# A change to a kernel

A Trainium2 kernel in Tile for eight cores. Each change is traced through the code before it is run; then its result is given, and at the end why.

## The inputs

From the reference program:

~~~python
D_MODEL = 2048
BATCH = 1
SEQ = 256
DEPTH = 1
MEM_LEN = 256
HEAD_DIM = 128
H_HGRN = 6
H_FOX = 6
H_MEM = 4
W_HGRN = H_HGRN * HEAD_DIM
W_FOX = H_FOX * HEAD_DIM
W_MEM = H_MEM * HEAD_DIM
D_FF = 128 * ((8 * D_MODEL // 3 + 127) // 128)
CHUNK = 64
Q_BLOCK = 128
N_BRANCH = 3
EPS = 1e-6
IN_SIZES = (W_HGRN, W_HGRN, W_HGRN, W_HGRN,
            W_FOX, W_FOX, W_FOX, H_FOX,
            W_MEM)
IN_COLS = sum(IN_SIZES)
IN_SPLITS = tuple(int(s) for s in np.cumsum(IN_SIZES)[:-1])
kernel_name = "hybrid_hgrn2_fox_mem_macaron"
_drawn_inputs = setup_float32
def setup_float32(seed: int = 0) -> dict:
    key = jax.random.key(0)
    ks = jax.random.split(key, 32)
    L = DEPTH
    def dense(k, fan_in, fan_out):
        return jax.random.normal(k, (L, fan_in, fan_out), jnp.float32) * fan_in ** -0.5
    def gain(k, n):
        return 1.0 + 0.05 * jax.random.normal(k, (L, n), jnp.float32)
    return {
        "x": jax.random.normal(ks[0], (BATCH, SEQ, D_MODEL), jnp.float32),
        "mem": jax.random.normal(ks[1], (BATCH, MEM_LEN, D_MODEL), jnp.float32),
        "ffn1_pre": gain(ks[2], D_MODEL),
        "ffn1_post": gain(ks[3], D_MODEL),
        "ffn1_wg": dense(ks[4], D_MODEL, D_FF),
        "ffn1_wu": dense(ks[5], D_MODEL, D_FF),
        "ffn1_wd": dense(ks[6], D_FF, D_MODEL),
        "mix_pre": gain(ks[7], D_MODEL),
        "mix_post": gain(ks[8], D_MODEL),
        "mem_norm": gain(ks[9], D_MODEL),
        "w_in": dense(ks[10], D_MODEL, IN_COLS),
        "hgrn_lb": 0.1 * jax.random.normal(ks[11], (DEPTH + 1, W_HGRN), jnp.float32),
        "hgrn_gnorm": gain(ks[12], W_HGRN),
        "fox_fb": 1.0 + 0.1 * jax.random.normal(ks[13], (L, H_FOX), jnp.float32),
        "w_mem_kv": dense(ks[14], D_MODEL, 2 * W_MEM),
        "w_hgrn_out": dense(ks[15], W_HGRN, D_MODEL),
        "w_fox_out": dense(ks[16], W_FOX, D_MODEL),
        "w_mem_out": dense(ks[17], W_MEM, D_MODEL),
        "w_gate": dense(ks[18], D_MODEL, N_BRANCH * D_MODEL),
        "w_o": dense(ks[19], D_MODEL, D_MODEL),
        "ffn2_pre": gain(ks[20], D_MODEL),
        "ffn2_post": gain(ks[21], D_MODEL),
        "ffn2_wg": dense(ks[22], D_MODEL, D_FF),
        "ffn2_wu": dense(ks[23], D_MODEL, D_FF),
        "ffn2_wd": dense(ks[24], D_FF, D_MODEL),
    }
def setup_float32(seed=0):
    import zlib
    import numpy as np
    out = dict(_drawn_inputs(seed))
    spreads = {}
    factors = {'mem_norm': 8.0, 'hgrn_lb': 64.0, 'fox_fb': 192.768, 'ffn2_post': 3.498, 'hgrn_gnorm': 8.0}
    for name, (base, spread) in spreads.items():
        noise = np.random.default_rng([zlib.crc32(name.encode()), seed]).standard_normal(out[name].shape)
        drawn = base * np.exp(spread * noise) if base else spread * noise
        out[name] = __import__('jax').numpy.asarray(drawn.astype(out[name].dtype))
    for name, factor in factors.items():
        out[name] = (out[name] * factor).astype(out[name].dtype)
    return out
def setup_inputs():
    return {k: jnp.asarray(v).astype(jnp.bfloat16) for k, v in setup_float32(0).items()}
~~~

## The kernel

This version passes the check below. Parts that the changes do not touch are left out, as marked.

~~~python
from concourse import mybir
import concourse.bass as bass
F32 = mybir.dt.float32
BF16 = mybir.dt.bfloat16
I32 = mybir.dt.int32
U8 = mybir.dt.uint8
ALU = mybir.AluOpType
ACT = mybir.ActivationFunctionType
AX = mybir.AxisListType
ENG = mybir.EngineType
M8 = ("core_a", "core_b", "hbm")
D = 2048
KT = 16
FF = 688
GROUPS = [list(range(8))]
EPS = 1e-6
SCALE = 128 ** -0.5
BLK = 16
NBLK = 128 // BLK
E80 = 5.540622384393510e34
def input_shard_spec():
    col = (None, None, M8)
    row = (None, M8, None)
    return {
        "ffn1_wg": col, "ffn1_wu": col, "ffn1_wd": row,
        "ffn2_wg": col, "ffn2_wu": col, "ffn2_wd": row,
        "w_hgrn_out": col, "w_fox_out": col, "w_mem_out": col,
        "w_o": row, "w_mem_kv": col, "mem": row,
    }
def kernel(tc, ins, outs):
    nc = tc.nc
    out = outs[0]
    V, S, PE, G, SP = nc.vector, nc.scalar, nc.tensor, nc.gpsimd, nc.sync
    NOSYNC = mybir.DependencyInfo(mybir.DependencyClass.NoSync, mybir.DependencyReason.DATA)
    SYNC = mybir.DependencyInfo(mybir.DependencyClass.Sync, mybir.DependencyReason.DATA)
    with tc.sbuf_pool(name="cst", bufs=1) as cst, \
            tc.sbuf_pool(name="wts", bufs=1) as wts, \
            tc.sbuf_pool(name="act", bufs=1) as act, \
            tc.sbuf_pool(name="tmp", bufs=1) as tmp, \
            tc.psum_pool(name="ps", bufs=8) as psp:
        def bank(name):
            return psp.tile([128, 512], F32, name=name, tag="bank")
        def bankb(name):
            return psp.tile([128, 1024], BF16, name=name, tag="bank")
        loads = []
        def load(o, i, depth=3, **kw):
            ins_ = SP.dma_start(out=o, in_=i, **kw)
            if len(loads) >= depth:
                tc.add_manual_dep(ins_.ins, loads[-depth].ins.name, SYNC, reason="limit outstanding loads")
            loads.append(ins_)
        xin = [act.tile([128, D], BF16, name=f"xin{h}", tag=f"part{h}") for h in range(2)]
        for c in range(2):
            SP.dma_start(out=xin[0][:, c * 1024:(c + 1) * 1024], in_=ins["x"][0, 0:128, c * 1024:(c + 1) * 1024])
        vec0 = cst.tile([16, 128], BF16, name="vec0")
        S.dma_start(out=vec0[:], in_=ins["ffn1_pre"][0, :].rearrange("(k p) -> k p", p=128))
        vecs = cst.tile([80, 128], BF16, name="vecs")
        vec_names = ["ffn1_post", "mix_pre", "mix_post", "ffn2_pre", "ffn2_post"]
        for i, n in enumerate(vec_names):
            S.dma_start(out=vecs[i * 16:(i + 1) * 16, :], in_=ins[n][0, :].rearrange("(k p) -> k p", p=128))
        def ffn_srcs(n):
            return (ins[f"ffn{n}_wg"][0, :, :].rearrange("(k p) c -> p k c", p=128),
                    ins[f"ffn{n}_wu"][0, :, :].rearrange("(k p) c -> p k c", p=128),
                    ins[f"ffn{n}_wd"][0, :, :])
        def load_gu(n, kk0, kk1, gt, ut):
            wg, wu, _ = ffn_srcs(n)
            for kk in range(kk0, kk1):
                a = wts.tile([128, 2, FF], BF16, name=f"wg{n}_{kk}", tag=f"wg{kk}")
                b = wts.tile([128, 2, FF], BF16, name=f"wu{n}_{kk}", tag=f"wu{kk}")
                if n == 1:
                    load(a[:], wg[:, 2 * kk:2 * kk + 2, :], 6)
                    load(b[:], wu[:, 2 * kk:2 * kk + 2, :], 6)
                else:
                    for q in range(2):
                        load(a[:, q, :], wg[:, 2 * kk + q, :], 4)
                        load(b[:, q, :], wu[:, 2 * kk + q, :], 4)
                gt.append(a)
                ut.append(b)
        def load_wd(n):
            wd = ffn_srcs(n)[2]
            ts = []
            for c in range(4):
                a = wts.tile([128, 6, 512], BF16, name=f"wd{n}_{c}", tag=f"wd{c}")
                cs = slice(c * 512, (c + 1) * 512)
                if n == 1:
                    load(a[:, 0:3, :], wd[0:384, cs].rearrange("(k p) c -> p k c", p=128), 6)
                    load(a[:, 3:5, :], wd[384:640, cs].rearrange("(k p) c -> p k c", p=128), 6)
                else:
                    for q0, q1 in ((0, 2), (2, 4), (4, 5)):
                        load(a[:, q0:q1, :], wd[q0 * 128:q1 * 128, cs].rearrange("(k p) c -> p k c", p=128), 4)
                load(a[0:48, 5, :], wd[640:688, cs], 6 if n == 1 else 4)
                ts.append(a)
            return ts
        gt1, ut1 = [], []
# ... lines 94 to 98 left out
        xs_in = act.tile([32, D], BF16, name="xs_in", tag="part1")
        mem_in = act.tile([128, 512], BF16, name="mem_in", tag="ipr0", padded_shape=[128, 1040])
        mem_g = act.tile([128, 512], BF16, name="mem_g", tag="ipr1", padded_shape=[128, 1040])
# ... lines 102 to 104 left out
        dyn = cst.tile([16, 128], BF16, name="dyn")
# ... lines 106 to 109 left out
        fb1 = cst.tile([128, 1], BF16, name="fb1")
# ... lines 111 to 114 left out
        wkv = wts.tile([128, 4, 4, 128], BF16, name="wkv")
# ... lines 116 to 121 left out
        for q in range(8):
            t = wts.tile([128, 2, 768], BF16, name=f"win{q}")
            for e in range(2):
                load(t[:, e, :], wsrc[:, q * 2 + e, :], 5)
            win.append(t)
        wgt = wts.tile([128, KT, 3, 256], BF16, name="wgate")
        for q in range(0, KT, 2):
# ... lines 129 to 132 left out
        wot = wts.tile([128, KT, 256], BF16, name="wout")
        k0 = 0
        for n, nk in (("w_hgrn_out", 6), ("w_fox_out", 6), ("w_mem_out", 4)):
            osrc = ins[n][0, :, :].rearrange("(k p) c -> p k c", p=128)
            for q in range(0, nk, 2):
                load(wot[:, k0 + q:k0 + q + 2, :], osrc[:, q:q + 2, :], 5)
            wout.append(wot[:, k0:k0 + nk, :])
            k0 += nk
        wo = wts.tile([128, 2, D], BF16, name="wo")
# ... lines 142 to 144 left out
        memall = [wts.tile([128, 8, 128], BF16, name=f"memall{j}", tag=f"wg{j}", padded_shape=[128, 8, 172]) for j in range(4)]
        mixAB = wts.tile([128, 1536], F32, name="mixAB", tag="wd0")
        mixCE = wts.tile([128, 1536], F32, name="mixCE", tag="wd2")
        mixDF = wts.tile([128, 3072], BF16, name="mixDF", tag="wd3")
        kvt = wts.tile([128, 3072], BF16, name="kvt", tag="wd1")
# ... lines 150 to 152 left out
        mixM = wts.tile([128, 2 * FF], BF16, name="mixM", tag="wg4")
        kvall = kvt[:, 0:2048].rearrange("p (r c) -> p r c", r=8)
        mixG = kvt[:, 2048:2816]
        ident = cst.tile([128, 128], BF16, name="ident")
        G.memset(ident[:], 0.0)
        G.affine_select(out=ident[:], in_=ident[:], compare_op=ALU.not_equal, fill=1.0, base=0,
                        pattern=[[-1, 128]], channel_multiplier=1)
        ones_b = cst.tile([128, 128], BF16, name="ones_b")
        G.memset(ones_b[:], 1.0)
        ones_f = cst.tile([128, 128], F32, name="ones_f")
        G.memset(ones_f[:], 1.0)
        tri_le = cst.tile([128, 128], F32, name="tri_le")
        G.affine_select(out=tri_le[:], in_=ones_f[:], compare_op=ALU.is_ge, fill=0.0, base=0,
                        pattern=[[1, 128]], channel_multiplier=-1)
        ngt = cst.tile([128, 128], F32, name="ngt")
        G.memset(ngt[:], -1.0)
        G.affine_select(out=ngt[:], in_=ngt[:], compare_op=ALU.is_gt, fill=0.0, base=0,
                        pattern=[[-1, 128]], channel_multiplier=1)
        maskneg = cst.tile([128, 128], BF16, name="maskneg")
        G.memset(maskneg[:], 0.0)
        G.affine_select(out=maskneg[:], in_=maskneg[:], compare_op=ALU.is_ge, fill=-1e30, base=0,
                        pattern=[[-1, 128]], channel_multiplier=1)
        mask01 = cst.tile([128, 128], U8, name="mask01")
        b4 = cst.tile([128, 128], F32, name="b4")
        G.affine_select(out=b4[:], in_=ones_f[:], compare_op=ALU.is_ge, fill=0.0, base=0,
                        pattern=[[-4, 32], [0, 4]], channel_multiplier=1)
        G.affine_select(out=b4[:], in_=b4[:], compare_op=ALU.is_ge, fill=0.0, base=3,
                        pattern=[[4, 32], [0, 4]], channel_multiplier=-1)
        eps_t = cst.tile([128, 1], F32, name="eps_t")
        G.memset(eps_t[:], EPS)
        sTs = act.tile([128, 128], BF16, name="sT")
        G.memset(sTs[:], 0.0)
        blk = [None, None]
        pid_v = V.partition_id()
        md = V.snap((pid_v + 2) % 4)
        V.tensor_copy(mask01[:], tri_le[:])
        sel = cst.tile([128, 32], BF16, name="sel")
        V.memset(sel[:], 0.0)
        b32s = cst.tile([128, 32], F32, name="b32s")
        b32 = cst.tile([128, 4, 32], F32, name="b32")
        V.tensor_reduce(out=b32s[:], in_=ident[:].rearrange("p (g t) -> p t g", t=32), axis=AX.X, op=ALU.add)
        V.tensor_copy(b32[:], b32s[:].unsqueeze(1).to_broadcast([128, 4, 32]))
        with nc.allow_low_precision("0/1 selection matrix"):
            V.tensor_reduce(out=sel[:, 0:16], in_=ident[:].rearrange("p (r t) -> p t r", t=16), axis=AX.X, op=ALU.add)
        def rsqrt(y, v, shape, nm):
            a = tmp.tile(shape, F32, name=f"rs_a{nm}", tag=f"rs_a{shape[1]}", bufs=2)
            yi = tmp.tile(shape, I32, name=f"rs_i{nm}", tag=f"rs_i{shape[1]}", bufs=2)
            V.tensor_single_scalar(yi[:], v.bitcast(I32), 1, op=ALU.logical_shift_right)
            V.tensor_scalar(y.bitcast(I32), yi[:], -1.0, float(0x5F3759DF), op0=ALU.mult, op1=ALU.add)
            for _ in range(2):
                V.scalar_tensor_tensor(out=a[:], in0=y, scalar=-0.5, in1=y, op0=ALU.mult, op1=ALU.mult)
                V.tensor_tensor(a[:], a[:], v, op=ALU.mult)
                V.scalar_tensor_tensor(out=y, in0=a[:], scalar=1.5, in1=y, op0=ALU.add, op1=ALU.mult)
        last_exp = {}
        def rstd_of(ss, rows, scale, nm, how):
            n = ss.shape[-1]
            y = act.tile([rows, n], F32, name=f"rstd{nm}") if n == 1 else tmp.tile([rows, n], F32, name=f"cy{nm}", tag="cy", bufs=2)
            if how == "act":
                v = tmp.tile([rows, n], F32, name=f"v{nm}", tag=f"rv{n}_{rows}", bufs=2)
                S.activation(v[:], ss, ACT.Ln, scale=scale, bias=eps_t[0:rows, :])
                last_exp[nm] = S.activation(y[:], v[:], ACT.Exp, scale=-0.5)
            else:
                v = tmp.tile([rows, n], F32, name=f"v{nm}", tag=f"rv{n}_{rows}", bufs=2)
                V.tensor_scalar(v[:], ss, scale, EPS, op0=ALU.mult, op1=ALU.add)
                rsqrt(y[:], v[:], [rows, n], nm)
            return y
        GPACK = [(0, 0, 0, 512), (0, 1, 512, 176), (1, 1, 0, 336), (1, 2, 336, 352)]
        BOFF = {(0, 0): 0, (0, 512): 0, (1, 0): 176, (1, 336): 0}
        st_ = {}
        last_silu = []
        last_hh = []
        def act_set(name, after=None):
            i = S.preload_act_table_set(name)
            if after is not None:
                tc.add_manual_dep(i.ins, after.ins.name, NOSYNC, reason="table switch after the last use of the old set")
            return i
        def gu_banks(n, h):
            return [bank(f"gu{n}{h}{i}") for i in range(3)]
        def gu_mm(banks, getu, w, k0, k1):
            for k in range(k0, k1):
                lhs = getu(k)
                for (which, b, c0, wd) in GPACK:
                    src = w[which][k // 2]
                    o = BOFF[(which, c0)]
                    PE.matmul(banks[b][:, o:o + wd], lhs, src[:, k % 2, c0:c0 + wd],
                              start=(k == 0 and o == 0), stop=(k == KT - 1), skip_group_check=True)
        def gu_act(n, h, banks, rstd):
            s = tmp.tile([128, FF], F32, name=f"s{n}{h}", tag="silu", padded_shape=[128, 768], bufs=2)
            hh = tmp.tile([128, FF], BF16, name=f"hh{n}{h}", tag="hh", bufs=2)
            S.activation(s[:, 0:512], banks[0][:], ACT.Silu, scale=rstd[:])
            last_silu.append(S.activation(s[:, 512:688], banks[1][:, 0:176], ACT.Silu, scale=rstd[:]))
            for c0, c1, ap in ((0, 336, banks[1][:, 176:512]), (336, 688, banks[2][:, 0:352])):
                last_hh.append(V.scalar_tensor_tensor(out=hh[:, c0:c1], in0=ap, scalar=rstd[:], in1=s[:, c0:c1],
                                                      op0=ALU.mult, op1=ALU.mult))
            return hh
        def gu_T(n, h, hh):
            tp = bankb(f"ht{n}{h}")
            for j in range(6):
                w_ = 128 if j < 5 else 48
                PE.transpose(tp[0:w_, j * 128:(j + 1) * 128], hh[:, j * 128:j * 128 + w_], ident[:])
            hT = tmp.tile([128, 6, 128], BF16, name=f"hT{n}{h}", tag="hT", bufs=2)
            V.tensor_copy(hT[:, 0:3, :], tp[:, 0:384].rearrange("p (j t) -> p j t", j=3))
            S.copy(hT[:, 3:5, :], tp[:, 384:640].rearrange("p (j t) -> p j t", j=2))
            S.copy(hT[0:48, 5, :], tp[0:48, 640:768])
            return hT
        def evac(dst, src, i):
            if i % 2 == 0:
                S.copy(dst, src)
            else:
                V.tensor_copy(dst, src)
        def down(n, h, hT, w, part):
            wd = w[2]
            for c in range(4):
                ps = bank(f"dn{n}{h}{c}")
                for j in range(6):
                    kp = 128 if j < 5 else 48
                    PE.matmul(ps[:], hT[0:kp, j, :], wd[c][0:kp, j, :],
                              start=(j == 0), stop=(j == 5))
                    if j == 2:
                        yield
                S.copy(part[:, c * 512:c * 512 + 256], ps[:, 0:256])
                V.tensor_copy(part[:, c * 512 + 256:(c + 1) * 512], ps[:, 256:512])
                if c % 2 == 1:
                    rs_send(f"f{n}", h, part, c // 2)
                yield
        def new_part(nm, h):
            return act.tile([128, D], BF16, name=f"part{nm}{h}", tag=f"part{h}")
        def bt(ap):
            return ap.unsqueeze(2).to_broadcast([128, 16, 16])
        def bk(ap):
            return ap.unsqueeze(1).to_broadcast([128, 16, 16])
        def rs_send(st, h, part, half):
            key = ("recv", st, h)
            if half == 0:
                st_[key] = act.tile([128, D], BF16, name=f"recv{st}{h}", tag=f"recv{h}", padded_shape=[128, 3072])
            recv = st_[key][:, half * 1024:(half + 1) * 1024]
            with tc.collective(replica_groups=GROUPS, shared_outs=[recv], sems=1, stream=f"s{h}{half}") as cc:
                inc = cc.remote_dma_broadcast_einops(recv, part[:, half * 1024:(half + 1) * 1024], remote_sem=cc.sems[0],
                                                     rearrange="R (S t) c -> S (R t) c")
                cc.wait_inc(cc.sems[0], inc, acquire=[recv])
        def rs_norm(st, h, xs, post, pre, how):
            nm = f"{st}{h}"
            recv = st_["recv", st, h]
            ps = bank(f"rs{nm}")
            for k in range(KT):
                PE.matmul(ps[:, k * 16:(k + 1) * 16], recv[:, k * 128:(k + 1) * 128], sel[:, 0:16], start=True, stop=True)
            hs = ps[:, 0:256].rearrange("p (k t) -> p k t", k=16)
            sq = tmp.tile([128, 16, 16], BF16, name=f"sq{nm}", tag="sq", bufs=2)
            S.activation(sq[:], hs, ACT.Square)
            hg = tmp.tile([128, 16, 16], F32, name=f"hg{nm}", tag="hg")
            V.tensor_tensor(hg[:], hs, bt(halfg[post]), op=ALU.mult)
            yield
            cs = bank(f"cs{nm}")
            for k in range(KT):
                PE.matmul(cs[:, 0:16], ones_b[:], sq[:, k, :], start=(k == 0), stop=(k == KT - 1))
            y = rstd_of(cs[:, 0:16], 128, 1.0 / D, f"a{nm}", how)
            V.tensor_tensor(hg[:], hg[:], bk(y[:]), op=ALU.mult)
            x1 = act.tile([128, 16, 16], F32, name=f"x1{nm}", tag=f"xres{h}", bufs=2)
            V.tensor_tensor(x1[:], hg[:], xs, op=ALU.add)
            ust = act.tile([128, 16, 17], BF16, name=f"us{nm}", tag=f"us{h}")
            us = ust[:, :, 0:16].rearrange("p t k -> p k t")
            sq2 = tmp.tile([128, 16, 16], F32, name=f"sqb{nm}", tag="sq2")
            S.activation(sq2[:], x1[:], ACT.Square)
            V.tensor_tensor(us, x1[:], bt(gv[pre]), op=ALU.mult)
            with nc.allow_low_precision("per-partition partial sums of squares"):
                V.tensor_reduce(out=ust[:, :, 16:17], in_=sq2[:].rearrange("p k t -> p t k"), axis=AX.X, op=ALU.add)
            uall = act.tile([128, 8, 16, 17], BF16, name=f"u{nm}", tag=f"u{h}")
            with tc.collective(replica_groups=GROUPS, shared_outs=[uall[:]], sems=1, stream=f"s{h}") as cc:
                inc = cc.remote_dma_broadcast_einops(uall[:], ust[:], remote_sem=cc.sems[0],
                                                     repeat="R p t k -> S p R t k")
                cc.wait_inc(cc.sems[0], inc, acquire=[uall[:]])
            uf = uall[:].rearrange("p r t k -> p (r t) k")
            st_[st, h] = (x1[:], (lambda k: uf[:, :, k]), uf)
        def token_rstd(st, h, how):
            uf = st_[st, h][2]
            ps = bank(f"tr{st}{h}")
            PE.matmul(ps[:, 0:1], uf[:, :, 16], ones_b[:, 0:1], start=True, stop=True)
            return rstd_of(ps[:, 0:1], 128, 1.0 / D, f"t{st}{h}", how)
        def run(gen):
            for _ in gen:
                pass
        def sigm(dst, src, nm, n, scale=-1.0):
            e = tmp.tile([128, n], F32, name=f"e{nm}", tag="silu" if n == 512 else f"sg{n}", bufs=2 if n == 512 else 1,
                         padded_shape=[128, 768 if n == 512 else n])
            S.activation(e[:], src, ACT.Exp, scale=scale)
            V.tensor_scalar(e[:], e[:], 1e38, 1.0, op0=ALU.min, op1=ALU.add)
            S.activation(e[:], e[:], ACT.Ln)
            S.activation(dst, e[:], ACT.Exp, scale=-1.0)
        def ip_start(h):
            r = token_rstd("f1", h, "act")
            nr = act.tile([128, 1], F32, name=f"nr{h}")
            V.tensor_scalar(nr[:], r[:], -1.0, None, op0=ALU.mult)
            st_["r", h], st_["nr", h] = r, nr
            st_["ip", h] = (bank(f"ipa{h}"), bank(f"ipb{h}"))
        def ip_mm(h, k0, k1):
            a, b = st_["ip", h]
            getu = st_["f1", h][1]
            for k in range(k0, k1):
                u = getu(k)
                w = win[k // 2]
                PE.matmul(a[:], u, w[:, k % 2, 0:512], start=(k == 0), stop=(k == KT - 1))
                PE.matmul(b[:, 0:256], u, w[:, k % 2, 512:768], start=(k == 0), stop=(k == KT - 1))
        def ip_send(h):
            a, b = st_["ip", h]
            r = st_["r", h]
            blk[h] = act.tile([128, 8, 130], BF16, name=f"blk{h}", tag=f"blk{h}")
            V.memset(blk[h][:, 0:8, 128:130], 0.0)
            V.memset(blk[h][:, 6:8, 0:128], 0.0)
            S.activation(blk[h][:, 0:4, 0:128], a[:].rearrange("p (s c) -> p s c", s=4), ACT.Copy, scale=r[:])
            V.tensor_scalar(blk[h][:, 4:6, 0:128], b[:, 0:256].rearrange("p (s c) -> p s c", s=2), r[:], None, op0=ALU.mult)
            V.tensor_scalar(blk[h][:, 0:6, 128:129], a[:, 250:256].unsqueeze(2), r[:], None, op0=ALU.mult)
            ipr = act.tile([128, 8, 130], BF16, name=f"ipr{h}", tag=f"ipr{h}")
            with tc.collective(replica_groups=GROUPS, shared_outs=[ipr[:]], sems=1, stream=f"s{h}") as cc:
                inc = cc.remote_dma_broadcast_einops(ipr[:], blk[h][:], remote_sem=cc.sems[0],
                                                     rearrange="R p S c -> S p R c")
                cc.wait_inc(cc.sems[0], inc, acquire=[ipr[:]])
            st_["ipr", h] = ipr
        def gates(h):
            g1 = bank(f"g1{h}")
            g2 = bank(f"g2{h}")
            getu = st_["f1", h][1]
            for k in range(KT):
                u = getu(k)
                for b in range(3):
                    dst = g1[:, b * 256:(b + 1) * 256] if b < 2 else g2[:, 0:256]
                    PE.matmul(dst, u, wgt[:, k, b, :], start=(k == 0 and b != 1), stop=(k == KT - 1), skip_group_check=True)
                if k % 2 == 1 and k < KT - 1:
                    yield
            nr = st_["nr", h]
            sg = act.tile([128, 3, 256], BF16, name=f"sg{h}", tag=f"sg{h}")
            sigm(sg[:, 0:2, :].rearrange("p a b -> p (a b)"), g1[:], f"g1{h}", 512, nr[:])
            sigm(sg[:, 2, :], g2[:, 0:256], f"g2{h}", 256, nr[:])
            st_["sg", h] = sg
            yield
        def mem_prep():
            ss = tmp.tile([128, 1], F32, name="mss")
            junk = act.tile([128, 512], BF16, name="mjunk", tag="blk0", padded_shape=[128, 1040])
            S.activation(junk[:], mem_in[:], ACT.Square, accum_out=ss[:])
            st_["mss"] = ss
        def mem_prep2():
            ps = bank("mss")
            PE.matmul(ps[:, 0:1], b4[:], st_["mss"][:], start=True, stop=True)
            y = rstd_of(ps[:, 0:1], 128, 1.0 / D, "mem", "dve")
            V.scalar_tensor_tensor(out=mem_in[:], in0=mem_in[:], scalar=y[:], in1=mem_g[:], op0=ALU.mult, op1=ALU.mult)
        def mem_T():
            ps = bankb("memT")
            mv_ = mem_in[:].rearrange("t (p j) -> t p j", j=4)
            for j in range(4):
                PE.transpose(ps[:, j * 128:(j + 1) * 128], mv_[:, :, j], ident[:])
            ms = mixM[:, 0:512]
            V.tensor_copy(ms, ps[:, 0:512])
            outs_ = [m[:] for m in memall]
            with tc.collective(replica_groups=GROUPS, shared_outs=outs_, sems=1, stream="m") as cc:
                inc = 0
                for j in range(4):
                    inc += cc.remote_dma_broadcast_einops(memall[j][:], ms[:, j * 128:(j + 1) * 128], remote_sem=cc.sems[0],
                                                          repeat="R p x -> S p R x")
                cc.wait_inc(cc.sems[0], inc, acquire=outs_)
        def mem_kv():
            ps = bank("kv")
            for k in range(KT):
                q, j = k // 4, k % 4
                PE.matmul(ps[:, 0:256], wkv[:, q, j, :], memall[j][:].rearrange("p r (t q) -> p r t q", q=4)[:, :, :, q], start=(k == 0), stop=(k == KT - 1))
            kvs = mixM[:, 512:768]
            V.tensor_copy(kvs, ps[:, 0:256])
            with tc.collective(replica_groups=GROUPS, shared_outs=[kvall[:]], sems=1, stream="m") as cc:
                inc = cc.remote_dma_broadcast_einops(kvall[:], kvs, remote_sem=cc.sems[0], repeat="R p c -> S p R c")
                cc.wait_inc(cc.sems[0], inc, acquire=[kvall[:]])
            yield
            yield
            mk = mixG[:, 256:512]
            mvT = mixG[:, 512:768]
            V.tensor_copy(mk.unsqueeze(1), kvall[:, bass.ds(md, 1), :])
            V.tensor_copy(mvT.unsqueeze(1), kvall[:, bass.ds(md + 4, 1), :])
            tp = bankb("mvt")
            for i in range(2):
                PE.transpose(tp[:, i * 128:(i + 1) * 128], mvT[:, i * 128:(i + 1) * 128], ident[:])
            mv = mixG[:, 0:256]
            V.tensor_copy(mv, tp[:, 0:256])
            st_["mkv"] = (mk, mv)
            yield
        def softmax(ps, n, nm):
            w = n * 128
            nm_ = tmp.tile([128, 1], F32, name=f"nm{nm}", tag="smx", bufs=2)
            V.tensor_reduce(out=nm_[:], in_=ps[:, 0:w], axis=AX.X, op=ALU.max, negate=True)
            j = 256 if nm[0] == "f" else 0
            p = mixE[:, j:j + 256]
            rs_ = tmp.tile([128, 1], F32, name=f"rsum{nm}", tag="smr", bufs=2)
            S.activation(p[:, 0:w], ps[:, 0:w], ACT.Exp, bias=nm_[:], accum_out=rs_[:])
            V.reciprocal(rs_[:], rs_[:])
            pb = mixF[:, j:j + 256]
            V.tensor_scalar(pb[:, 0:w], p[:, 0:w], rs_[:], None, op0=ALU.mult)
            return pb
        def heads(h):
            ipr = st_["ipr", h]
            oT = act.tile([128, 3, 128], BF16, name=f"oT{h}")
            v, hog, fv = ipr[:, 2, 0:128], ipr[:, 3, 0:128], ipr[:, 6, 0:128]
            tp = bankb(f"hT{h}")
            for i, r in enumerate((0, 1, 5, 4, 7)):
                PE.transpose(tp[:, i * 128:(i + 1) * 128], ipr[:, r, 0:128], ident[:])
            sg = mixA[:, 256:512]
            sigm(sg[:], tp[:, 0:256], f"hs{h}", 256)
            fqm = mixF[:, 1024:1280]
            V.tensor_scalar(fqm[:], tp[:, 384:640], SCALE, None, op0=ALU.mult)
            fkT = act.tile([128, 128], BF16, name=f"fkT{h}")
# ... lines 458 to 465 left out
            V.tensor_tensor_scan(bc[:], ones_f[:], lg[:], 0.0, op0=ALU.mult, op1=ALU.add)
            ff = ipr[:, 7, 128:129]
            x = tmp.tile([128, 4], F32, name=f"ffx{h}", tag="ffx", bufs=2)
            V.tensor_scalar(x[:, 0:1], ff, fb[:], None, op0=ALU.add)
# ... lines 470 to 473 left out
            nlfb = act.tile([128, 128], F32, name=f"nlfb{h}")
# ... lines 475 to 480 left out
            for o, i0, w, ke in ((0, 0, 64, mixA), (256, 4, 128, mixB)):
                kes.append((ke[:, 0:4 * w].rearrange("p (i s) -> p i s", s=w), i0, w))
                khs.append(khb[:, o:o + 4 * w].rearrange("p (i s) -> p i s", s=w))
            qe = mixC[:, 256:384]
            V.tensor_tensor(qe[:].rearrange("p (i l) -> p i l", l=BLK), bcr, mid.to_broadcast([128, NBLK, BLK]), op=ALU.subtract)
# ... lines 486 to 491 left out
            mk, mv = st_["mkv"]
            psm = bank(f"ms{h}")
            PE.matmul(psm[:, 0:256], fqm[:, 128:256], mk, start=True, stop=True)
            pbm = softmax(psm, 2, f"m{h}")
            psf = bank(f"fs{h}")
            n = h + 1
            for b in range(n):
                o = psf[:, b * 128:(b + 1) * 128]
                fk_, _, nl_ = st_["fox", b]
                PE.matmul(o, fqm[:, 0:128], fk_[:], start=(b == 0), stop=False, skip_group_check=True)
                PE.matmul(o, nl_[:], tri_le[:] if b == h else ngt[:], start=False, stop=(b != h), skip_group_check=True)
                if b == h:
                    PE.matmul(o, ident[:], maskneg[:], start=False, stop=True, skip_group_check=True)
            pbf = softmax(psf, n, f"f{h}")
            qh = mixD[:, 768:896]
# ... lines 507 to 512 left out
            for i in range(NBLK):
                kh_ = khs[i // 4][:, i % 4, :]
                w = 64 if i < 4 else 128
                PE.matmul(sps[0:w, i * BLK:(i + 1) * BLK], kh_, qh[:, i * BLK:(i + 1) * BLK], start=True, stop=True)
            V.copy_predicated(sTs[0:64, 0:64], mask01[0:64, 0:64], sps[0:64, 0:64])
            V.copy_predicated(sTs[:, 64:128], mask01[:, 64:128], sps[:, 64:128])
# ... lines 519 to 528 left out
            if h == 1:
# ... lines 530 to 532 left out
                V.tensor_tensor(qbb[:], qb[:], qT[:], op=ALU.mult)
            else:
                kend = mixC[:, 384:512]
                S.activation(kend[:], bc[:], ACT.Exp, scale=-1.0, bias=bc[:, 127:128])
# ... lines 537 to 542 left out
            ops = bank(f"ho{h}")
            PE.matmul(ops[:, 0:128], sTs[:], v, start=True, stop=(h == 0))
            if h == 1:
                PE.matmul(ops[:, 0:128], qbb[:], st_["S"][:], start=False, stop=True)
            ss = tmp.tile([128, 2], F32, name=f"hss{h}", tag="hss", bufs=2)
            junk = tmp.tile([128, 128], BF16, name=f"hjunk{h}", tag="hjunk")
# ... lines 549 to 554 left out
            for i in range(2):
                PE.matmul(pom[:, 0:128], mv[:, i * 128:(i + 1) * 128], pTm[:, i, :], start=(i == 0), stop=(i == 1))
            S.copy(oT[:, 2, :], pom[:, 0:128])
            pof = bank(f"fo{h}")
            for i in range(n):
                PE.matmul(pof[:, 0:128], st_["fox", i][1], pTf[:, i, :], start=(i == 0), stop=(i == n - 1))
            S.copy(oT[:, 1, :], pof[:, 0:128])
            if h == 0:
                tp = bankb("kebt")
                PE.transpose(tp[:, 0:128], keb[:], ident[:])
                kebT = mixD[:, 1024:1152]
                V.tensor_copy(kebT[:], tp[:, 0:128])
            yield
            tp = bankb(f"hot{h}")
            PE.transpose(tp[:, 0:128], og[:], ident[:])
            V.tensor_scalar(oT[:, 0, :], tp[:, 0:128], gn, None, op0=ALU.mult)
            oall = act.tile([128, 8, 3, 128], BF16, name=f"oall{h}", tag=f"recv{h}")
            with tc.collective(replica_groups=GROUPS, shared_outs=[oall[:]], sems=1, stream=f"s{h}") as cc:
                inc = cc.remote_dma_broadcast_einops(oall[:], oT[:], remote_sem=cc.sems[0], repeat="R p j t -> S p R j t")
                cc.wait_inc(cc.sems[0], inc, acquire=[oall[:]])
            st_["oall", h] = oall
            if h == 0:
                sp = bank("state")
                PE.matmul(sp[:, 0:128], kebT[:], v, start=True, stop=True)
                S_ = act.tile([128, 128], BF16, name="S_")
                V.tensor_copy(S_[:], sp[:, 0:128])
                st_["S"] = S_
            yield
        def outproj(h):
            oall, sg = st_["oall", h], st_["sg", h]
            y1 = bank(f"y1{h}")
            y2 = bank(f"y2{h}")
            for b, nk in ((0, 6), (1, 6), (2, 4)):
                dst = y1[:, b * 256:(b + 1) * 256] if b < 2 else y2[:, 0:256]
                for k in range(nk):
                    src = oall[:, k if b < 2 else 2 + k, b, :]
                    PE.matmul(dst, src, wout[b][:, k, :], start=(k == 0 and b != 1), stop=(k == nk - 1), skip_group_check=True)
            m = tmp.tile([128, 3, 256], BF16, name=f"mg{h}", tag="silu", padded_shape=[128, 6, 256], bufs=2)
            V.tensor_tensor(m[:, 0:2, :], y1[:].rearrange("p (a b) -> p a b", a=2), sg[:, 0:2, :], op=ALU.mult)
# ... lines 594 to 596 left out
            for j in range(2):
                for b in range(3):
                    PE.matmul(tp[:, j * 128:(j + 1) * 128], m[:, b, j * 128:(j + 1) * 128], ident[:],
                              start=(j == 0 and b == 0), stop=(b == 2), skip_group_check=True)
            mT = tmp.tile([128, 2, 128], BF16, name=f"mT{h}", tag="mT")
            V.tensor_copy(mT[:], tp[:, 0:256].rearrange("p (j t) -> p j t", j=2))
            yield
            part = new_part("m", h)
            for c in range(4):
                ps = bank(f"wo{h}{c}")
                for j in range(2):
                    PE.matmul(ps[:], mT[:, j, :], wo[:, j, c * 512:(c + 1) * 512], start=(j == 0), stop=(j == 1))
                S.copy(part[:, c * 512:c * 512 + 256], ps[:, 0:256])
                V.tensor_copy(part[:, c * 512 + 256:(c + 1) * 512], ps[:, 256:512])
                if c % 2 == 1:
                    rs_send("m", h, part, c // 2)
            yield
        def finish_prep(h):
            x1b = tmp.tile([128, 16, 16], BF16, name=f"x1b{h}", tag="sq", bufs=2)
            V.tensor_copy(x1b[:], st_["m", h][0])
            ps = bank(f"xr{h}")
            V.memset(ps[:], 0.0)
            for k in range(KT):
                g, kk = k // 4, k % 4
                PE.matmul(ps[32 * g:32 * g + 16, kk * 128:(kk + 1) * 128], x1b[:, k, :], ident[:], start=True, stop=True)
            xf = act.tile([128, 1040], BF16, name=f"xf{h}", tag=f"ipr{h}")
            V.tensor_copy(xf[:, 0:512], ps[:])
            st_["xf", h] = xf
        def finish(h):
            recv = st_["recv", "f2", h]
            xf = st_["xf", h]
            fo = xf[:, 512:1024]
            ps = bank(f"fs{h}")
            for g in range(4):
                PE.matmul(ps[32 * g:32 * g + 32, :], sel[:], recv[:, g * 512:(g + 1) * 512], start=True, stop=True)
            ss = tmp.tile([128, 1], F32, name=f"fss{h}", tag="fss", bufs=2)
            junk = tmp.tile([128, 512], BF16, name=f"fjunk{h}", tag="silu", padded_shape=[128, 1536], bufs=2)
            S.activation(junk[:, 0:512], ps[:], ACT.Square, accum_out=ss[:])
            t = act.tile([128, 520], F32, name=f"ft{h}", tag=f"blk{h}")
            V.tensor_tensor(t[:, 0:512], ps[:], st_["gp"][:], op=ALU.mult)
            yield
            cs = bank(f"fc{h}")
            PE.matmul(cs[:, 0:1], b32[:].rearrange("p g t -> p (g t)"), ss[:], start=True, stop=True)
            y = rstd_of(cs[:, 0:1], 128, 1.0 / D, f"fin{h}", "act")
            V.scalar_tensor_tensor(out=fo, in0=t[:, 0:512], scalar=y[:], in1=xf[:, 0:512], op0=ALU.mult, op1=ALU.add)
            fin = act.tile([128, D], BF16, name=f"outt{h}", tag=f"part{h}")
            pieces = [fin[:, g * 512:(g + 1) * 512] for g in range(4)]
            with tc.collective(replica_groups=GROUPS, shared_outs=pieces, sems=4, stream=f"s{h}") as cc:
                incs = [cc.remote_dma_broadcast_einops(pieces[g], fo[32 * g:32 * g + 16, :], remote_sem=cc.sems[g],
                                                       repeat="R t c -> S (R t) c") for g in range(4)]
                for g in range(4):
                    cc.wait_inc(cc.sems[g], incs[g], acquire=[pieces[g]])
            for g in range(4):
                (SP if g % 2 == 0 else S).dma_start(out=out[0, h * 128:(h + 1) * 128, g * 512:(g + 1) * 512], in_=pieces[g])
        class Fill:
            def __init__(self):
                self.q = []
            def add(self, *gens):
                self.q.extend(gens)
            def run(self, n=10 ** 6):
                while n > 0 and self.q:
                    try:
                        next(self.q[0])
                        n -= 1
                    except StopIteration:
                        self.q.pop(0)
        with tc.manual_schedule(engines={ENG.PE, ENG.Pool}):
            vt = cst.tile([128, 96], F32, name="vt")
            gv = {n: vt[:, i * 16:(i + 1) * 16] for i, n in enumerate(vec_names)}
            gv["ffn1_pre"] = vt[:, 80:96]
            act_set("silu_and_others")
            xT, rstd0 = [], []
            def x_T(h, c):
                ps = bankb(f"tp{h}{c}")
                for k in range(8):
                    kk = c * 8 + k
                    PE.transpose(ps[:, k * 128:(k + 1) * 128], xin[h][:, kk * 128:(kk + 1) * 128], ident[:])
                return ps
            def x_evac(h, c, ps):
                return V.tensor_tensor(xT[h][:, c * 8:(c + 1) * 8, :], ps[:].rearrange("p (k t) -> p k t", k=8),
                                gv["ffn1_pre"][:, c * 8:(c + 1) * 8].unsqueeze(2).to_broadcast([128, 8, 128]), op=ALU.mult)
            for h in range(2):
                xT.append(act.tile([128, KT, 128], BF16, name=f"xT{h}", tag=f"u{h}", padded_shape=[128, 17, 128]))
# ... lines 680 to 684 left out
            def getx(h):
                return lambda k: xT[h][:, k, :]
# ... lines 687 to 695 left out
            for n in ("ffn1_post", "ffn2_post"):
                t = cst.tile([128, 16], F32, name=f"half_{n}")
# ... lines 698 to 700 left out
            for h in range(2):
                ss = tmp.tile([128, 1], F32, name=f"ss{h}", tag="rr_ss", bufs=2)
                junk = act.tile([128, D], BF16, name=f"xjunk{h}", tag=f"recv{h}", padded_shape=[128, 3072])
                S.activation(junk[:], xin[h][:], ACT.Square, accum_out=ss[:])
                with tc.issue_after(last_evac.ins):
                    rstd0.append(rstd_of(ss[:], 128, 1.0 / D, f"x{h}", "dve"))
            with tc.issue_after(last_evac.ins):
                mem_prep()
            gu_mm(b1, getx(1), w1, 0, 4)
# ... lines 710 to 731 left out
            for h in range(2):
                t = act.tile([128, 16, 16], F32, name=f"xs{h}", tag=f"xres{h}", bufs=2)
                V.tensor_copy(t[:], xsp[:, 0:512].rearrange("p (k h t) -> p k h t", k=16, h=2)[:, :, h, :])
                xs.append(t[:])
            parts[1] = new_part("f1", 1)
            d1 = down(1, 1, hT1, w1, parts[1])
# ... lines 738 to 748 left out
            dt = cst.tile([128, 4], F32, name="dt")
            V.tensor_copy(dt[:], dps[:, 0:4])
            lb = cst.tile([128, 4], F32, name="lb")
            lbx = cst.tile([128, 5], F32, name="lbx")
# ... lines 753 to 762 left out
            fb = cst.tile([128, 1], F32, name="fb")
# ... lines 764 to 809 left out
            gp = act.tile([128, 512], BF16, name="gp", tag="sg0", padded_shape=[128, 768])
# ... lines 811 to 835 left out
            hh1 = gu_act(2, 1, b1, rt1)
            with tc.issue_after(last_hh[-1].ins):
                V.tensor_scalar(gp[:], gp[:], 0.5, None, op0=ALU.mult)
            act_set("natural_log_exp_and_others", last_silu[-1])
            parts = [new_part("f2", 0), new_part("f2", 1)]
            run(down(2, 0, hT0, w2, parts[0]))
            hT1 = gu_T(2, 1, hh1)
            d1 = down(2, 1, hT1, w2, parts[1])
            finish_prep(0)
            next(d1)
            next(d1)
            finish_prep(1)
            next(d1)
            next(d1)
            f0 = finish(0)
            next(f0)
            next(d1)
            run(f0)
            run(d1)
            run(finish(1))
~~~

## The check

Each version is built for the chip and then run in the instruction-level simulator with its race detector on. The run must end, and the outputs must be finite and agree with the reference within bounds. A version can fail by a data race, a semaphore race, a deadlock, NaN or inf, wrong values, a read of memory that it has not written, or a refusal by the build. The simulator fills memory that was never written with NaN and refuses most reads of bytes that still belong to an earlier tile. Tile gives a tile its slot at its first write; tiles of one tag take their slots in the order in which the code first writes them, while other ready work may be reordered; a deadlock over slots is found when the kernel is built.

## Change 1, to the kernel above

~~~diff
--- before.py
+++ after.py
@@ -218,6 +218,25 @@
             return y
         GPACK = [(0, 0, 0, 512), (0, 1, 512, 176), (1, 1, 0, 336), (1, 2, 336, 352)]
         BOFF = {(0, 0): 0, (0, 512): 0, (1, 0): 176, (1, 336): 0}
+        open_sends = []
+        def settle(keep):
+            while len(open_sends) > keep:
+                cc, slot, inc, src = open_sends.pop(0)
+                cc.wait_inc(slot, inc, acquire_for_writing=src, block_collective=True)
+        def exchange(stream, pairs, each=False, **pattern):
+            settle(3)
+            settled = len(open_sends) > 0
+            dsts = [d for d, _ in pairs]
+            n = len(pairs) if each else 1
+            with tc.collective(replica_groups=GROUPS, shared_outs=dsts, sems=n + 1 if settled else 20, stream=stream) as cc:
+                inc = [0] * n
+                slots = cc.sems[-(n + 1):]
+                for i, (d, s_) in enumerate(pairs):
+                    q = i if each else 0
+                    inc[q] += cc.remote_dma_broadcast_einops(d, s_, remote_sem=slots[q], local_sem=slots[n], **pattern)
+                for q in range(n):
+                    cc.wait_inc(slots[q], inc[q], acquire=[dsts[q]] if each else dsts)
+            open_sends.append((cc, slots[n], nc.gpsimd.remote_dma_broadcast_local_sem_inc * len(pairs), [s_ for _, s_ in pairs]))
         st_ = {}
         last_silu = []
         last_hh = []
@@ -286,10 +305,7 @@
             if half == 0:
                 st_[key] = act.tile([128, D], BF16, name=f"recv{st}{h}", tag=f"recv{h}", padded_shape=[128, 3072])
             recv = st_[key][:, half * 1024:(half + 1) * 1024]
-            with tc.collective(replica_groups=GROUPS, shared_outs=[recv], sems=1, stream=f"s{h}{half}") as cc:
-                inc = cc.remote_dma_broadcast_einops(recv, part[:, half * 1024:(half + 1) * 1024], remote_sem=cc.sems[0],
-                                                     rearrange="R (S t) c -> S (R t) c")
-                cc.wait_inc(cc.sems[0], inc, acquire=[recv])
+            exchange(f"s{h}{half}", [(recv, part[:, half * 1024:(half + 1) * 1024])], rearrange="R (S t) c -> S (R t) c")
         def rs_norm(st, h, xs, post, pre, how):
             nm = f"{st}{h}"
             recv = st_["recv", st, h]
@@ -317,10 +333,7 @@
             with nc.allow_low_precision("per-partition partial sums of squares"):
                 V.tensor_reduce(out=ust[:, :, 16:17], in_=sq2[:].rearrange("p k t -> p t k"), axis=AX.X, op=ALU.add)
             uall = act.tile([128, 8, 16, 17], BF16, name=f"u{nm}", tag=f"u{h}")
-            with tc.collective(replica_groups=GROUPS, shared_outs=[uall[:]], sems=1, stream=f"s{h}") as cc:
-                inc = cc.remote_dma_broadcast_einops(uall[:], ust[:], remote_sem=cc.sems[0],
-                                                     repeat="R p t k -> S p R t k")
-                cc.wait_inc(cc.sems[0], inc, acquire=[uall[:]])
+            exchange(f"s{h}", [(uall[:], ust[:])], repeat="R p t k -> S p R t k")
             uf = uall[:].rearrange("p r t k -> p (r t) k")
             st_[st, h] = (x1[:], (lambda k: uf[:, :, k]), uf)
         def token_rstd(st, h, how):
@@ -362,10 +375,7 @@
             V.tensor_scalar(blk[h][:, 4:6, 0:128], b[:, 0:256].rearrange("p (s c) -> p s c", s=2), r[:], None, op0=ALU.mult)
             V.tensor_scalar(blk[h][:, 0:6, 128:129], a[:, 250:256].unsqueeze(2), r[:], None, op0=ALU.mult)
             ipr = act.tile([128, 8, 130], BF16, name=f"ipr{h}", tag=f"ipr{h}")
-            with tc.collective(replica_groups=GROUPS, shared_outs=[ipr[:]], sems=1, stream=f"s{h}") as cc:
-                inc = cc.remote_dma_broadcast_einops(ipr[:], blk[h][:], remote_sem=cc.sems[0],
-                                                     rearrange="R p S c -> S p R c")
-                cc.wait_inc(cc.sems[0], inc, acquire=[ipr[:]])
+            exchange(f"s{h}", [(ipr[:], blk[h][:])], rearrange="R p S c -> S p R c")
             st_["ipr", h] = ipr
         def gates(h):
             g1 = bank(f"g1{h}")
@@ -402,12 +412,7 @@
             ms = mixM[:, 0:512]
             V.tensor_copy(ms, ps[:, 0:512])
             outs_ = [m[:] for m in memall]
-            with tc.collective(replica_groups=GROUPS, shared_outs=outs_, sems=1, stream="m") as cc:
-                inc = 0
-                for j in range(4):
-                    inc += cc.remote_dma_broadcast_einops(memall[j][:], ms[:, j * 128:(j + 1) * 128], remote_sem=cc.sems[0],
-                                                          repeat="R p x -> S p R x")
-                cc.wait_inc(cc.sems[0], inc, acquire=outs_)
+            exchange("m", [(outs_[j], ms[:, j * 128:(j + 1) * 128]) for j in range(4)], repeat="R p x -> S p R x")
         def mem_kv():
             ps = bank("kv")
             for k in range(KT):
@@ -415,9 +420,7 @@
                 PE.matmul(ps[:, 0:256], wkv[:, q, j, :], memall[j][:].rearrange("p r (t q) -> p r t q", q=4)[:, :, :, q], start=(k == 0), stop=(k == KT - 1))
             kvs = mixM[:, 512:768]
             V.tensor_copy(kvs, ps[:, 0:256])
-            with tc.collective(replica_groups=GROUPS, shared_outs=[kvall[:]], sems=1, stream="m") as cc:
-                inc = cc.remote_dma_broadcast_einops(kvall[:], kvs, remote_sem=cc.sems[0], repeat="R p c -> S p R c")
-                cc.wait_inc(cc.sems[0], inc, acquire=[kvall[:]])
+            exchange("m", [(kvall[:], kvs)], repeat="R p c -> S p R c")
             yield
             yield
             mk = mixG[:, 256:512]
@@ -569,9 +572,7 @@
             PE.transpose(tp[:, 0:128], og[:], ident[:])
             V.tensor_scalar(oT[:, 0, :], tp[:, 0:128], gn, None, op0=ALU.mult)
             oall = act.tile([128, 8, 3, 128], BF16, name=f"oall{h}", tag=f"recv{h}")
-            with tc.collective(replica_groups=GROUPS, shared_outs=[oall[:]], sems=1, stream=f"s{h}") as cc:
-                inc = cc.remote_dma_broadcast_einops(oall[:], oT[:], remote_sem=cc.sems[0], repeat="R p j t -> S p R j t")
-                cc.wait_inc(cc.sems[0], inc, acquire=[oall[:]])
+            exchange(f"s{h}", [(oall[:], oT[:])], repeat="R p j t -> S p R j t")
             st_["oall", h] = oall
             if h == 0:
                 sp = bank("state")
@@ -639,13 +640,10 @@
             PE.matmul(cs[:, 0:1], b32[:].rearrange("p g t -> p (g t)"), ss[:], start=True, stop=True)
             y = rstd_of(cs[:, 0:1], 128, 1.0 / D, f"fin{h}", "act")
             V.scalar_tensor_tensor(out=fo, in0=t[:, 0:512], scalar=y[:], in1=xf[:, 0:512], op0=ALU.mult, op1=ALU.add)
+            settle(1 - h)
             fin = act.tile([128, D], BF16, name=f"outt{h}", tag=f"part{h}")
             pieces = [fin[:, g * 512:(g + 1) * 512] for g in range(4)]
-            with tc.collective(replica_groups=GROUPS, shared_outs=pieces, sems=4, stream=f"s{h}") as cc:
-                incs = [cc.remote_dma_broadcast_einops(pieces[g], fo[32 * g:32 * g + 16, :], remote_sem=cc.sems[g],
-                                                       repeat="R t c -> S (R t) c") for g in range(4)]
-                for g in range(4):
-                    cc.wait_inc(cc.sems[g], incs[g], acquire=[pieces[g]])
+            exchange(f"s{h}", [(pieces[g], fo[32 * g:32 * g + 16, :]) for g in range(4)], each=True, repeat="R t c -> S (R t) c")
             for g in range(4):
                 (SP if g % 2 == 0 else S).dma_start(out=out[0, h * 128:(h + 1) * 128, g * 512:(g + 1) * 512], in_=pieces[g])
         class Fill:
@@ -853,3 +851,4 @@
             run(f0)
             run(d1)
             run(finish(1))
+            settle(0)
~~~

### Trace

1. The diff, hunk by hunk.
 - New `open_sends`, `settle`, `exchange`: a queue of open sends, deferred local waits, and one collective helper with n remote slots and one local slot.
 - `rs_send`: source `part` (tag `part{h}`), destination `recv` (tag `recv{h}`), stream `s{h}{half}`.
 - `rs_norm`: source `ust` (tag `us{h}`), destination `uall` (tag `u{h}`).
 - `ip_send`: source `blk[h]` (tag `blk{h}`), destination `ipr`.
 - `mem_T`: four pairs out of `mixM` (tag `wg4`) into `memall`, one remote slot.
 - `mem_kv`: source `mixM[:, 512:768]`, destination `kvall`.
 - `heads`: source `oT`, which has its own name and tag, destination `oall`.
 - `finish`: `settle(1 - h)` before `fin` (tag `part{h}`), then four pairs with `each=True`.
 - End: `settle(0)`.

2. Are the slot indices and counts right? For n = 1 and an open send, `sems=2` and `slots = cc.sems[-2:]`; slot 0 is remote and slot 1 local. On the first exchange `open_sends` is empty, so `sems=20` and the slots are 18 and 19. With `each=True` and four pairs, n = 4, five slots are asked for, `slots[q]` for q = 0..3 are remote and `slots[4]` local. Every index exists. In `mem_T` q stays 0, so `inc[0]` sums four returned increments, which is what the removed loop did. `acquire=dsts` covers all four pieces; with `each`, `[dsts[q]]` covers one. The received side keeps its old waits.

3. Is the local threshold right? Each pair issues one `remote_dma_broadcast_einops`, and the threshold is `remote_dma_broadcast_local_sem_inc * len(pairs)`: one unit for a single pair, four for `mem_T` and `finish`. If one einops call posts exactly that constant locally, the wait means all sources were read. Whether the `rearrange` form posts more is not printed, and the Trainium skill does not say. The constant comes from the builder's own engine object, so no mismatch appears in the printed code.

4. Which exchange settles which? `settle(3)` runs before a send is appended, so at most four are open. Exchange i settles up to i-4. First trips: exchanges 0, 1, 2, 3 settle none; exchange 4 pops exchange 0. `settled` is true from exchange 1 on, since three or fewer entries remain but not zero.

5. Can a deferred wait hold a source's slot that an earlier send needs? The pop names `src` in `acquire_for_writing`, so the old tile stays in use until that wait. The first-stage `part0` goes to `partm0` only in `outproj(0)`; between them lie the sends of `f1`, two `uall`, two `ipr` and one `oall`, which is more than four. `us{h}` is next taken in the second `rs_norm`, also more than four exchanges later. `blk{h}` is next taken by `ft{h}` in `finish`, and `oT` is never retaken.

6. The tight tag is `part{h}` between `m` and `f2`. The calls that order `outproj` and `rs_norm` are left out. If the sends go m0a, m0b, m1a, m1b, u0, u1, f20a, f20b, then f20b settles m1b before `partf21` is written. If u0 falls before m1a, then m1b is settled only at the head of f21a's exchange. `partf21` would then be written after that wait while traced before it. Does this close a cycle? The Pool wait for m1b depends only on m1b's own sending; it stands before f21a's send, which needs the new part. No instruction ahead of the wait needs `partf21`, so the chain runs forward in either order.

7. `finish`, in numbers. `run(down(2, 0, ...))` sends f20a and f20b. Four `next(d1)` calls reach the end of c = 1 and send f21a. Open then: at most one older entry, f20a, f20b, f21a. Inside `run(f0)`, `settle(1)` pops all but f21a, so both halves of `partf20` are done before `fin` takes `part0`. Exchange fin0 finds one open entry and asks for five semaphores. `run(d1)` sends f21b, leaving f21a, fin0, f21b. In `finish(1)`, `settle(0)` pops all three before `fin` takes `part1`. Without that call, the pop would follow the send needing the slot; it is there. Exchange fin1 is again on an empty queue and asks for 20, using the last five. The closing `settle(0)` pops it, so no send is left open.

8. `mixM` on `wg4`: the `mem_kv` write to columns 512:768 is disjoint from the columns 0:512 that `mem_T` sends. The next tile on `wg4` is `wg2_4`, filled by an SP load. The load now waits for the kv send's settlement, four exchanges later. The place of `load_gu(2, ...)` is left out. The intervening sends read activations, `wgt`, `wot` and `wo`, whose loads come earlier in the code, so a stalled FFN2 load blocks none of them on what is printed.

9. Can the settles make the eight cores wait on each other? A settle for exchange i-4 needs only that exchange's sending to end, which needs its receivers to have been ready. Every core runs one program, in one order on Pool under `manual_schedule`, so a core at exchange i waits only on work earlier in all eight orders. No cycle is found.

10. Can a later collective take a semaphore whose local wait is still open? The `with` block closes before `cc.wait_inc(slot, ...)`. Only the first and the last exchange ask for 20; those between ask for 2 or 5, while up to four local slots are pending. If closing returned semaphores at once, a later exchange could increment a slot still awaited. `block_collective=True` on the late wait points to an interface that ties it to its collective, but the allocation rule is not printed. This stays the main doubt. For amount, two requests of 20 and under twenty of 2, plus one of 5, stay below the 256 on the core, of which some are reserved, even without recycling, with the 27 of the scheduler added.

11. Does the change weaken data ordering? The removed blocks had only receive waits; all return. The new waits order the reuse of the sources, as the Trainium skill asks: a completion semaphore, not queue position, shows that a DMA is done. In the exchanges of one pair, one local semaphore per in-flight send follows its warning about two DMAs sharing one. No new tile, bank or operand is introduced, so no unwritten read arises.

12. Forecast. The riskiest new access is the rewriting of `part{h}` by `fin`, closed by `settle(1 - h)`. Slot cycles and counts close on the printed lines. What remains open is a semaphore reused under a deferred wait; the printed lines do not establish it. A pass is the likelier result.

Verdict before the run: it passes the check (chance of passing: 66 in 100).

### Result

The version passed the check.

## Why change 1 passed

A near version deadlocked:

~~~text
concourse.bass_interp.DeadlockException: Deadlock detected!
Tile outt0_1997 (needed by I-1999, InstRemoteDMABroadcastHostgenTriggerAnt from kernel.py::231) is waiting for a slot of tag 'part0' of pool 'act' (bufs=1); all of that tag's slots are held by partf20_1848.
If the tiles on a line above must be live at the same time, raise bufs= for their tag or give some of them another tag.
Core 0, ins I-2000, InstRegisterAlu from kernel.py::231 deadlocked waiting for instruction I-1999, InstRemoteDMABroadcastHostgenTriggerAnt from kernel.py::231 to start in instruction I-2000
[cut]
~~~

From that version to this one:

~~~diff
--- before.py
+++ after.py
@@ -641,4 +641,5 @@
             y = rstd_of(cs[:, 0:1], 128, 1.0 / D, f"fin{h}", "act")
             V.scalar_tensor_tensor(out=fo, in0=t[:, 0:512], scalar=y[:], in1=xf[:, 0:512], op0=ALU.mult, op1=ALU.add)
+            settle(1 - h)
             fin = act.tile([128, D], BF16, name=f"outt{h}", tag=f"part{h}")
             pieces = [fin[:, g * 512:(g + 1) * 512] for g in range(4)]
~~~

The place most easily broken is the reuse of `part{h}` in `finish`. `part0` is one slot (`bufs=1`, by the near version's message), and `partf20` is the source of two deferred sends. Their local waits are declared only when `settle` pops them, with `acquire_for_writing=src, block_collective=True`, so the old tile is held until a Pool wait that stands where `settle` stands.

At `finish(0)` the last three open sends are both halves of `partf20` and the first half of `partf21`. `exchange` itself calls only `settle(3)`, which pops neither half of `partf20`. `settle(1 - h)` is `settle(1)` there: it leaves only the `partf21` send and puts the waits on `partf20` ahead of the send into `fin`. At `finish(1)`, `settle(0)` does the same for `partf21`.

The near version lacks exactly that line. Its message says `outt0_1997`, needed by the broadcast trigger I-1999, waits for the slot held by `partf20_1848`. The waits that free it come later on Pool, behind that trigger, so neither moves. The slot rule is in the message; the order of the waits is in the code.

The trace in hindsight. The forecast was right. Step 7 decided it: it counted f20a, f20b and f21a open and showed `settle(1)` popping both halves of `partf20` before `fin`.

Step 7's "at most one older entry" is consistent with `settle(3)` at f21a: after it at most four are open.

At least three statements slipped, and none of them changes the forecast. Step 4 says that `settled` is true from exchange 1 on, but `settle(0)` in `finish(1)` empties the queue, so it is false for the last exchange, as step 7 says. Step 10 counts under twenty requests of 2: the code makes 24 exchanges (twelve by `rs_send`, four by `rs_norm`, two each by `ip_send`, `heads` and `finish`, one each by `mem_T` and `mem_kv`), so 21 of them ask for 2, and the sum is 87, still below the 256 on the core, of which some are reserved. Step 8 is loose where it lets the sends read `wgt`, `wot` and `wo`: the sends read only activation tiles, and the matmuls behind them read the weights. Steps 5, 6 and 8 rested partly on left-out call orders, and step 3 on the value of the local constant.

The pass settles, for the simulator, the thresholds of step 3, the `part{h}` and `wg4` orders of steps 6 and 8, and the semaphore reuse doubted in step 10. It settles nothing about the chip.

To carry over. When a send's local wait is deferred and run as a blocking Pool wait, check for every tile that reuses the source's slot that the wait is issued before the first Pool instruction that needs the new tile.
